# A change to a kernel

A Trainium2 kernel in raw Bass. Each change is traced through the code before it is run; then its result is given, and at the end why.

## The inputs

From the reference program:

~~~python
D_MODEL = 1024
BATCH = 1
SEQ = 512
DEPTH = 2
HEAD_DIM = 64
D_MIX = D_MODEL
DN_HEADS = 6
DN_WIDTH = DN_HEADS * HEAD_DIM
FX_HEADS = 6
FX_WIDTH = FX_HEADS * HEAD_DIM
POOL_GROUPS = 4
POOL_WIDTH = D_MIX - DN_WIDTH - FX_WIDTH
POOL_GROUP_DIM = POOL_WIDTH // POOL_GROUPS
POOL_WINDOWS = (2, 4, 8, 16)
CONV_WIDTH = 4
DN_CHUNK = 64
FX_BLOCK = 128
D_FF = 2816
N_EXPERTS = 8
TOP_K = 2
D_FF_EXPERT = 1536
N_DENSE = (DEPTH + 1) // 2
N_MOE = DEPTH // 2
EPS = 1e-6
N_IN = 4 * DN_WIDTH + 2 * DN_HEADS + 3 * FX_WIDTH + FX_HEADS + POOL_WIDTH
F32 = jnp.float32
DEPTH_2 = 1
CHUNK = 64
N_MEM = 256
A_HEADS = 8
A_HEAD_DIM = 64
A_WIDTH = A_HEADS * A_HEAD_DIM
DECAY_LORA = 64
AAA_LORA = 64
GATE_LORA = 128
LNX_EPS = 64e-5
B_BLOCKS = 8
B_WIDTH = 512
B_BLOCK_DIM = B_WIDTH // B_BLOCKS
B_CONV = 4
LRU_C = 8.0
X_HEADS = 4
X_HEAD_DIM = D_MODEL // X_HEADS
FFN_CONV = 3
NORM_EPS = 1e-6
RWKV_COLS = 3 * A_WIDTH + DECAY_LORA + AAA_LORA + GATE_LORA
_drawn_inputs = setup_inputs
def setup_inputs(seed=0):
    out = dict(first_inputs(seed))
    for name, value in second_inputs(seed + 1).items():
        if name != "x":
            out[name + "_2"] = value
    return out
def setup_inputs(seed=0):
    import zlib
    import numpy as np
    out = dict(_drawn_inputs(seed))
    spreads = {}
    factors = {'fx_qnorm': 3.849,
     'fx_knorm': 3.444,
     'b_in_2': 2.725,
     'k_k_2': 8.0,
     'k_a_2': 3.254,
     'lnx_g_2': 4.09,
     'lnx_b_2': 8.0,
     'conv_b_b_2': 3.892,
     'b_rg_a_2': 8.0,
     'b_rg_x_2': 8.0,
     'norm_x_g_2': 8.0,
     'norm_mem_g_2': 7.849,
     'ffn_conv_b_2': 33.618,
     'norm_ffn_g_2': 8.0}
    for name, (base, spread) in spreads.items():
        noise = np.random.default_rng([zlib.crc32(name.encode()), seed]).standard_normal(out[name].shape)
        drawn = base * np.exp(spread * noise) if base else spread * noise
        out[name] = __import__('jax').numpy.asarray(drawn.astype(out[name].dtype))
    for name, factor in factors.items():
        out[name] = (out[name] * factor).astype(out[name].dtype)
    return out
~~~

## The kernel

This version passes the check below. Parts that the changes do not touch are left out, as marked.

~~~python
import math
from contextlib import ExitStack
import concourse.bass as bass
from concourse import mybir
F32 = mybir.dt.float32
F32R = mybir.dt.float32r
ALU = mybir.AluOpType
ACT = mybir.ActivationFunctionType
AX = mybir.AxisListType
P = 128
T = 512
D = 1024
DT = D // P
TT = T // P
HD = 64
CH = 64
# ... lines 17 to 23 left out
        self.nc, self.ins, self.out = nc, ins, out
# ... lines 25 to 39 left out
    def sem(self, name):
        s = self.m.free_sems.pop() if self.m.free_sems else self.nc.alloc_semaphore(f"{name}_{self.what}_{len(self.sems)}")
        self.sems.append(s)
        return s
# ... lines 44 to 59 left out
def row_params(m):
    rows, i = [], m.ins
    def vectors(names, ap, n, width=P, twice=False):
        src = ap.rearrange("(k p) -> k p", p=width)
        rows.append((names, src, n // width, width, twice))
# ... lines 65 to 86 left out
def setup_phase(m, persist):
# ... lines 88 to 90 left out
    stages = -(-total // P)
    m.early = Early(m, EARLY_AT)
    m.ident = persist.sb("ident", [P, P])
    m.ones = persist.sb("ones", [P, P])
    m.pair_ones = persist.sb("pair_ones", [P, P])
    m.params = persist.sb("params", [P, stages * P])
    m.xT = persist.sb("xT", [P, DT, T])
# ... lines 98 to 100 left out
    m.act_lo = persist.sb("act_lo", [P, DT, T], F32R)
    m.eps = persist.sb("eps", [P, 1])
    mask_buffers(m, persist)
    with Phase(m, "setup") as ph:
        stage = ph.sb("stage", [P, stages, P])
# ... lines 106 to 112 stand in the diff
            for v, name in enumerate(names):
                m.columns[name] = at + v * n
            done = 0
            while done < len(names) * n:
                k = min(len(names) * n - done, P - at % P)
                for o in (0, HD) if twice else (0,):
                    places.append((at // P, at % P, k, o, width, src[done:done + k, :]))
                at += k
                done += k
        @block.gpsimd
        def _(pool):
            pool.memset(stage[:, :, :], 0.0).then_inc(zeroed, 1)
            pool.memset(m.ident[:, :], 0.0).then_inc(const, 1)
            pool.memset(m.ones[:, :], 1.0).then_inc(const, 1)
            pool.memset(m.eps[:, :], EPS).then_inc(const, 1)
            pool.memset(m.pair_ones[:, :], 0.0).then_inc(const, 1)
            pool.wait_ge(const, 4)
            pool.memset(m.pair_ones[0:HD, 0:HD], 1.0).then_inc(const, 1)
            pool.memset(m.pair_ones[HD:P, HD:P], 1.0).then_inc(const, 1)
# ... lines 132 to 167 stand in the diff
class Norm:
    def __init__(self, m, ph, ps, x, gain, hi, lo, nt=DT, n=T, full=None):
        self.m, self.x, self.gain, self.hi, self.lo, self.nt, self.n = m, x, gain, hi, lo, nt, n
        self.sq = full if full is not None else ph.sb("sq", [P, nt, n])
        self.rstd = ph.sb("rstd", [P, n])
        self.sums = ps[:, 0, 0:n]
        self.squared, self.summed, self.root, self.done, self.rounded = (
# ... lines 175 to 189 left out
    def scale(self, dve):
        dve.wait_ge(self.root, 2)
        for k in range(self.nt):
            dve.scalar_tensor_tensor(out=self.sq[:, k, :], in0=self.x[:, k, :], scalar=col(self.m, self.gain, k), in1=self.rstd[:, :],
                                     op0=ALU.mult, op1=ALU.mult).then_inc(self.done, 1)
    def round_tiles(self, act):
        for k in range(self.nt):
            act.wait_ge(self.done, k + 1)
            act.activation(self.hi[:, k, :], self.sq[:, k, :], ACT.Copy).then_inc(self.rounded, 1)
    def rest_tiles(self, dve):
        for k in range(self.nt):
            dve.wait_ge(self.rounded, k + 1)
            dve.tensor_tensor(self.lo[:, k, :], self.sq[:, k, :], self.hi[:, k, :].bitcast(F32), ALU.subtract).then_inc(self.done, 1)
class Deferred:
    def __init__(self, m, ph, ps, x, gain, hi, lo, n=T, full=None, rstd=None, keep=None):
        self.m, self.x, self.gain, self.hi, self.lo, self.n = m, x, gain, hi, lo, n
        self.known = rstd is not None
        self.rstd = rstd if self.known else keep if keep is not None else ph.sb("rstd", [P, n])
        self.hi_done, self.done = ph.sem("x_rounded"), ph.sem("x_split")
# ... lines 209 to 216 left out
    def roots(self, act):
        for k in range(DT):
            act.activation(self.hi[:, k, :], self.x[:, k, :], ACT.Copy, scale=col(self.m, self.gain, k)).then_inc(self.hi_done, 1)
# ... lines 220 to 240 left out
    def scale(self, dve):
        for k in range(DT):
            dve.wait_ge(self.hi_done, k + 1)
            dve.scalar_tensor_tensor(out=self.lo[:, k, :], in0=self.x[:, k, :], scalar=col(self.m, self.gain, k),
                                     in1=self.hi[:, k, :].bitcast(F32), op0=ALU.mult, op1=ALU.subtract).then_inc(self.done, 1)
# ... lines 246 to 250 left out
class Split:
    def __init__(self, ph, tiles, hi, lo):
        self.tiles, self.hi, self.lo = tiles, hi, lo
        self.rounded, self.done = ph.sem("y_rounded"), ph.sem("y_done")
# ... lines 255 to 283 left out
class Early:
    def __init__(self, m, at):
        self.tile = m.nc.alloc_sbuf_tensor_at("early", [P, EARLY], F32, offset=at)
        self.landed, self.sent = m.nc.alloc_semaphore("early_landed"), 0
    def load(self, sp, sources):
        kt, width, at = sources[0].shape[1], sum(src.shape[2] for src in sources), 0
        for src in sources:
# ... lines 291 to 299 left out
        self.after, self.tiles_a_group = after, tiles_a_group
        self.taken, self.base, self.begin = None, None, None
# ... lines 302 to 319 left out
def dense_phase(m, make_jobs, what="dense", first=None, then=None):
    nc = m.nc
    with Phase(m, what) as ph:
# ... lines 323 to 325 left out
        ps = ph.banks()
# ... lines 327 to 329 left out
        jobs = make_jobs(ph, ps, first)
        early_landed = m.early.sent
        block = ph.enter_context(nc.Block())
        group0, land0 = [], []
        g = 0
        at = [[0, 0], [0, 0]]
# ... lines 336 to 348 left out
        def bank(j, k):
# ... lines 350 to 358 left out
        def _(sp):
            for j, job in enumerate(jobs):
                def body(i, k, j=j, job=job):
# ... lines 362 to 365 left out
                    for q in range(2):
# ... lines 367 to 370 left out
                        for src in sources[:job.loads[0]] if q == 0 else sources[job.loads[0]:]:
                            width = src.shape[2]
# ... lines 373 to 382 left out
            def _(pool):
                first.add_up(pool)
# ... lines 385 to 432 left out
        def _(dve):
            dve.nop().then_inc(split, 4)
            dve.nop().then_inc(taken, 2)
            def rest_unit(j, i, k, halves=(0, 1)):
                slot, unit, _ = place(j, i, k)
                for q in halves:
                    dve.wait_ge(rounded, unit * 2 + (q + 1))
                    dve.tensor_tensor(jobs[j].view(w_lo[slot], q), raw_view(j, i, k, q), jobs[j].view(w_hi[slot], q).bitcast(F32),
                                      ALU.subtract).then_inc(split, 1)
            def empty(j, i, k):
                dve.wait_ge(full, i * 2 + (group0[j] + k + 3))
                dve.wait_ge(taken, i * 2 + (group0[j] + k + 2))
                jobs[j].dve(dve, i * 2 + k, bank(j, k), i * 2 + (k + 1)).then_inc(taken, 1)
            walk(dve, rest_unit, empty, first and first.scale, first and first.rest_tiles, first and first.root_ready)
        @block.tensor
        def _(pe):
            pe.nop().then_inc(full, 2)
            for j, job in enumerate(jobs):
                def body(i, k, j=j, job=job):
# ... lines 452 to 454 left out
                    for f in range(job.nf):
# ... lines 456 to 459 left out
                        out = ps[:, bank(j, k) + f, 0:job.n]
                        for t in range(job.kt):
                            x_hi, x_lo = job.hi[:, t, :], job.lo[:, t, :]
                            if begins and f == 0:
                                if j == 0 and first:
                                    pe.wait_ge(first.done, first.ready(t))
# ... lines 466 to 479 left out
def swiglu_jobs(m, ph, ps, buffers, norm, gate, up, down, ft, first):
# ... lines 481 to 484 left out
    def act(eng, g, b, n, src=None, func=ACT.Silu):
        if src is None:
            eng.wait_ge(scaled, n)
        eng.activation(s[:, :], s[:, :] if src is None else src, func).then_inc(silu_done, 1)
        eng.wait_ge(h_done, n)
        eng.activation(hid_hi[:, bass.ds(g, 1), :], h[:, :], ACT.Copy).then_inc(h_rounded, 1)
# ... lines 491 to 504 left out
    def dve_down(eng, g, b, n):
        dst = m.xT[:, bass.ds(g * nf, nf), :]
        return eng.tensor_tensor(dst, dst, ps[:, b:b + nf, :], ALU.add)
    return [Job(ft, 2, load, m.act_hi, m.act_lo, dve, act),
            Job(DT // nf, nf, load_down, hid_hi, hid_lo, dve_down, kt=ft, after=first)]
def ffn_phase(m, then):
    gate, up, down = m.ins["ffn_gate"][0], m.ins["ffn_up"][0], m.ins["ffn_down"][0]
    half = 11
    def jobs(ph, ps, norm):
        buffers, jobs = swiglu_buffers(ph, half), []
        for s in range(2):
            f = slice(s * half * P, (s + 1) * half * P)
            jobs += swiglu_jobs(m, ph, ps, buffers, norm, gate[:, f], up[:, f], down[f, :], half, 2 * s)
        return jobs
    dense_phase(m, jobs, "ffn", norm_of(m, "norm2_0"), then)
def mask_buffers(m, persist):
    m.eye = persist.sb("eye", [P, CH])
    m.upto = persist.sb("upto", [P, CH])
    m.before = persist.sb("before", [P, CH])
    m.never = persist.sb("never", [P, TT * CH])
    m.level = persist.sb("level", [P, 6, CH])
# ... lines 526 to 531 stand in the diff
        nonlocal n
        n += 1
        ins.then_inc(done, 1)
        pool.wait_ge(done, n)
    def keep(view, base, pattern, mult, op=ALU.is_ge, fill=0.0):
        step(pool.affine_select(out=view, in_=view, compare_op=op, fill=fill, base=base, pattern=pattern,
                                channel_multiplier=mult))
    halves = (slice(0, CH), slice(CH, P))
    for mask, base in ((m.upto, 0), (m.before, -1)):
        step(pool.memset(mask[:, :], 1.0))
        for half in halves:
            keep(mask[half, :], base, [[1, CH]], -1)
    step(pool.memset(m.never[:, :], 0.0))
    step(pool.memset(m.eye[:, :], 0.0))
    for half in halves:
        keep(m.never[half, :], 0, [[0, TT], [1, CH]], -1, fill=-1e30)
        keep(m.eye[half, :], 0, [[-1, CH]], 1, op=ALU.not_equal, fill=1.0)
    for l in range(6):
        b = 1 << l
        blocks = CH // (2 * b)
        mask = m.level[:, l, :]
        step(pool.memset(mask, 1.0))
        for half in halves:
# ... lines 555 to 565 stand in the diff
    pass
def chunk_phase(m, r):
    nc = m.nc
    H, pairs = r.heads, r.heads // 2
    L = 6
    with Phase(m, "chunk") as ph:
# ... lines 572 to 574 left out
        ps = ph.banks()
        formed, masked = ph.sem("formed"), ph.sem("masked")
# ... lines 577 to 582 left out
        block = ph.enter_context(nc.Block())
# ... lines 584 to 589 left out
        def place(s, out, bank, t):
            return ps[rows(out), 2 * s + bank, t * CH:(t + 1) * CH]
# ... lines 592 to 601 left out
        def _(pool):
            for l in range(L):
                for p in range(pairs):
                    if l == 0:
                        pool.wait_ge(formed, n_forms * p + 1)
                    else:
                        pool.wait_ge(p1_full, step_of(l - 1, p))
                    if l == 1:
                        pool.wait_ge(xt_new, p + 1)
                        pool.wait_ge(nt_swapped, p + 1)
                    pool.tensor_tensor(nb[:, p], nt[:, p], eight(m.level[:, l, :]), ALU.mult).then_inc(masked, 1)
        @block.tensor
        def _(pe):
            def form(s, p, lhs, rhs, done):
# ... lines 616 to 618 left out
                last.then_inc(done, 1)
            def first_level(p):
                pe.wait_ge(masked, p + 1)
# ... lines 622 to 768 left out
        ps = ph.banks()
        u_full, u_new, s_full, s_dec, s_new = (ph.sem(s) for s in ("u_full", "u_new", "s_full", "s_dec", "s_new"))
        held = ph.sb("held", [P, pairs, HD])
        block = ph.enter_context(nc.Block())
# ... lines 773 to 828 left out
        ps = ph.banks()
        begun, full, kept = ph.sem("begun"), ph.sem("full"), ph.sem("kept")
        block = ph.enter_context(nc.Block())
# ... lines 832 to 856 left out
        def _(dve):
            for p in range(pairs):
                dve.wait_ge(full, p + 1)
                y = r.y_t[:, p, :].rearrange("p (t h n) -> p h t n", t=TT, h=2)
                new = ps[:, 2 * p:2 * p + 2, 0:TT * CH].rearrange("p h (t n) -> p h t n", t=TT)
                if r.decayed:
                    dve.tensor_copy(y, new).then_inc(kept, 1)
                else:
                    dve.tensor_tensor(y, y, new, ALU.add).then_inc(kept, 1)
def turn_part(m, ph, ps, pairs, n=T, banks=8):
    nt = n // P
    tiles = [(src, dst, tile) for src, dst, k in pairs for tile in range(k)]
    turned, kept = ph.sem("turned"), ph.sem("kept")
    def tensor(pe):
        for k, (src, _, tile) in enumerate(tiles):
# ... lines 872 to 877 left out
        for k, (_, dst, tile) in enumerate(tiles):
# ... lines 879 to 885 left out
        block = ph.enter_context(m.nc.Block())
        @block.tensor
        def _(pe):
            turn.tensor(pe)
        @block.vector
        def _(dve):
            turn.vector(dve)
def plain_job(m, w, first, groups, nf, dst, hi=None, lo=None, **more):
# ... lines 894 to 901 left out
    return Job(groups, nf, load, hi if hi is not None else m.act_hi, lo if lo is not None else m.act_lo, dve, n=more.get("n", T))
def add_job(m, w, ps, nf=2):
    def load(g):
        return two_loads(k_major(w), g * (nf * P), nf)
    def dve(eng, g, b, n):
        dst = m.xT[:, bass.ds(g * nf, nf), :]
# ... lines 908 to 914 left out
def woven_phase(m, what, make_groups, first, make_aside):
    nc = m.nc
    with Phase(m, what) as ph:
# ... lines 918 to 920 left out
        ps = ph.banks()
# ... lines 922 to 926 left out
        block = ph.enter_context(nc.Block())
        halves = [(g, k) for g in range(len(groups)) for k in range(2)]
        N = len(halves)
        bank = lambda g: 4 * (g % 2)
        early_landed = m.early.sent
        landed_by, total = [], [0, 0, 0]
        for h, (g, _) in enumerate(halves):
# ... lines 934 to 936 left out
        def _(sp):
            aside.sync(sp)
            for h, (g, k) in enumerate(halves):
# ... lines 940 to 944 left out
                for src in groups[g].sources:
                    width = src.shape[2]
                    sp.dma_start(raw[h % 3][:, :, at:at + width], src[:, k * HALF:(k + 1) * HALF, :]).then_inc(landed[h % 3], 16)
                    at += width
                assert at == COLS
        @block.gpsimd
        def _(pool):
            norm.add_up(pool)
            aside.gpsimd(pool)
        @block.scalar
        def _(act):
            def round_half(h):
                if h < N:
# ... lines 958 to 963 left out
                    act.activation(w_hi[h % 2][:, :, :], raw[h % 3][:, :, :], ACT.Copy).then_inc(rounded, 1)
# ... lines 965 to 974 left out
        def _(dve):
# ... lines 976 to 983 left out
            for h in range(N):
# ... lines 985 to 988 left out
                if k:
                    dve.wait_ge(full, h + 1)
                    aside.start(dve, g)
                    groups[g].evict(dve, bank(g)).then_inc(taken, 1)
                aside.vector(dve, h)
        @block.tensor
        def _(pe):
            for h, (g, k) in enumerate(halves):
# ... lines 997 to 999 left out
                for f in range(3):
                    out = ps[:, bank(g) + f, :]
                    for t in range(HALF):
                        x = k * HALF + t
                        if g == 0 and f == 0:
                            pe.wait_ge(norm.done, norm.ready(x))
# ... lines 1006 to 1015 left out
def dn_aside(m, ph, ps, taken, l, mix, s, r, fx):
# ... lines 1017 to 1028 left out
    ratio, width = ph.sb("ratio", [P, 2, 16]), ph.sb("width", [P, 2])
    (tap, conv, silu, squared, summed, logged, rooted, normed) = (
        ph.sem(n) for n in ("tap", "conv", "silu", "squared", "summed", "logged", "rooted", "normed"))
    (fsquared, fsummed, flogged, frooted, fnormed) = (
        ph.sem(n) for n in ("fsquared", "fsummed", "flogged", "frooted", "fnormed"))
# ... lines 1034 to 1039 stand in the diff
        sp.dma_start(pool_w[:, :, :], m.ins["pool_w"][l].rearrange("(j k) c d -> (k c) j d", k=2)).then_inc(landed, 16)
    def gpsimd(pool):
        n = 0
        pool.memset(eps_q[:, :], HD * EPS).then_inc(consts, 1)
        for j, o, win in groups:
            pool.memset(width[o:o + HD, j:j + 1], 1.0 / win).then_inc(consts, 1)
# ... lines 1046 to 1051 left out
        pool.memset(r.lhs_rows[0:HD, :], 0.0).then_inc(rows_done, 1)
        pool.wait_ge(consts, CONSTS)
        pool.wait_ge(rows_done, 1)
        pool.memset(r.rhs_rows[:, :], 0.0).then_inc(rows_done, 1)
        pool.wait_ge(rows_done, 2)
        pool.memset(fx.k_even[HD:P, :], 0.0).then_inc(rows_done, 1)
        pool.wait_ge(rows_done, 3)
        pool.memset(r.lhs_rows[R, :], 1.0).then_inc(rows_done, 1)
        pool.memset(r.rhs_rows[32:38, :], 1.0).then_inc(rows_done, 1)
        pool.memset(r.rhs_rows[F, :], 1.0).then_inc(rows_done, 1)
# ... lines 1062 to 1067 stand in the diff
        pool.wait_ge(f_dve, 3)
        pool.tensor_scalar(fx.k_even[F, :], kb[F, 2], -1.0, None, ALU.mult).then_inc(rows_done, 1)
        pool.tensor_copy(r.rhs_rows[96:102, :], kb[F, 2]).then_inc(rows_done, 1)
        pool.wait_ge(rows_done, ROWS)
        pool.tensor_scalar(fx.q_even[HD:P, :], r.rhs_rows[HD:P, :], r.row_of_head[HD:P, 0:1], None, ALU.mult).then_inc(rows_done, 1)
# ... lines 1073 to 1086 left out
    def keep(act, n, dst, p, bank=7):
        act.wait_ge(turned, n)
        act.activation(dst[:, :, p * P:(p + 1) * P], ps[:, bank, :].rearrange("p (t n) -> p t n", t=TT), ACT.Copy).then_inc(kept, 1)
# ... lines 1090 to 1093 left out
    def scalar(act, h):
# ... lines 1095 to 1130 left out
        if h == 9:
# ... lines 1132 to 1134 left out
            for n, (j, o, _) in enumerate(groups):
                act.wait_ge(p_full, n + 1)
                act.activation(xp[o:o + HD, j, :], ps[o:o + HD, 3 + 4 * (n % 2), :], ACT.Copy,
# ... lines 1138 to 1144 left out
        if h == 11:
            keep(act, 1, r.a_tok, 0)
            head_log(act, 0, 0)
            head_log(act, 0, 1)
            keep(act, 2, r.bd_tok, 0)
# ... lines 1150 to 1200 left out
    def step(dve, ins):
        steps[0] += 1
        ins.then_inc(pooled, 1)
        dve.wait_ge(pooled, steps[0])
    def means(dve, j):
        src, into, other = xp[:, j], spare[:, 0], spare[:, 1]
        for k in range(2 * j + 2):
# ... lines 1208 to 1211 left out
            src, into, other = into, other, into
# ... lines 1213 to 1288 left out
    def turn(pe, src, p, bank=7):
# ... lines 1290 to 1359 left out
def forget_attention_part(m, ph, ps, r, fx, masked):
# ... lines 1361 to 1365 left out
        ph.sem(s) for s in ("v_turned", "v_kept", "even_copied", "even_own", "odd_own", "odd_keys"))
    scored, causal, topped, exped, inverse, normed, turned, kept, out_full, out_kept = (
        ph.sem(s) for s in ("scored", "causal", "topped", "exped", "inverse", "normed", "turned", "kept", "out_full", "out_kept"))
# ... lines 1369 to 1498 left out
def dn_core_phase(m, layer, r, fx, then):
    nc = m.nc
    pairs, L = 3, 6
    with Phase(m, "core") as ph:
# ... lines 1503 to 1506 left out
        ps = ph.banks()
        own_0, own_1, own_2, formed, masked = (ph.sem(s) for s in ("own_0", "own_1", "own_2", "formed", "masked"))
# ... lines 1509 to 1518 left out
        block = ph.enter_context(nc.Block())
# ... lines 1520 to 1709 left out
        def _(sp):
            m.early.load(sp, then)
# ... lines 1712 to 1848 left out
            r.last = s.sb("last", [P, 3, NCH])
# ... lines 1850 to 1878 left out
def router_phase(m, prob, chosen, x_tok):
    nc = m.nc
    E = EXPERTS
    gain = "norm2_1"
    with Phase(m, "router") as ph:
# ... lines 1884 to 1891 left out
        ps = ph.banks()
# ... lines 1893 to 1896 left out
        block = ph.enter_context(nc.Block())
        pieces = [(t, half) for t in range(TT) for half in range(2)]
        @block.sync
        def _(sp):
            sp.dma_start(w[:, :, :], k_major(m.ins["router"][0])).then_inc(landed, 16)
        @block.gpsimd
        def _(pool):
            pool.memset(lower[:, :, :, :], 1.0).then_inc(lower_done, 1)
            pool.wait_ge(lower_done, 1)
            pool.affine_select(out=lower[:, :, :, :], in_=lower[:, :, :, :], compare_op=ALU.is_ge, fill=0.0, base=-1,
                               pattern=[[0, TT], [1, E], [-1, E]], channel_multiplier=0).then_inc(lower_done, 1)
        @block.scalar
        def _(act):
# ... lines 1910 to 1921 left out
            def keep(some):
                for n in some:
                    t, half = pieces[n]
                    act.wait_ge(turned, n + 1)
                    act.activation(x_tok[:, t, half * BANK:(half + 1) * BANK], ps[:, 2 + n % 5, :], ACT.Copy,
                                   scale=rstd_tok[:, t:t + 1]).then_inc(kept, 1)
# ... lines 1928 to 1967 left out
            def step(ins):
                nonlocal n
                n += 1
                ins.then_inc(v_done, 1)
                dve.wait_ge(v_done, n)
# ... lines 1973 to 2012 left out
def items_phase(m, prob, chosen, x_tok, x_rows, place, lists, table, slots, spare, piece):
    nc = m.nc
    E, N = EXPERTS, ITEM_COLS
    assert ITEMS <= N
    with Phase(m, "items") as ph:
# ... lines 2018 to 2021 left out
        chosen_t, prob_t, run, one, nth = (ph.sb(n, [P, T]) for n in ("chosen_t", "prob_t", "run", "one", "nth"))
        tiles, more, begin, end = (ph.sb(n, [P, 1]) for n in ("tiles", "more", "begin", "end"))
        mine, before, shift = (ph.sb(n, [P, N]) for n in ("mine", "before", "shift"))
        ps = ph.banks()
        counted, turned, v_done, nth_full, ended, made, stored = (
            ph.sem(s) for s in ("counted", "turned", "v_done", "nth_full", "ended", "made", "stored"))
        block = ph.enter_context(nc.Block())
# ... lines 2029 to 2031 left out
        def _(pool):
            pool.iota(ints[:, :], [[1, P]], base=1, channel_multiplier=0).then_inc(counted, 1)
            pool.iota(more_ints[:, :, :], [[0, 4], [1, QUAD]], base=P + 1, channel_multiplier=0).then_inc(counted, 1)
            pool.iota(rows_i[:, :], [[1, N]], base=0, channel_multiplier=0).then_inc(counted, 1)
            pool.iota(first_i[:, :], [[0, 1]], base=0, channel_multiplier=1).then_inc(counted, 1)
            pool.iota(own_i[:, :, :], [[P, TT], [0, N]], base=0, channel_multiplier=1).then_inc(counted, 1)
        @block.sync
        def _(sp):
            for t in range(TT):
                sp.dma_start(x_rows[t * P:(t + 1) * P, :], x_tok[:, t, :]).then_inc(stored, 16)
            sp.wait_ge(stored, 16 * TT)
# ... lines 2043 to 2067 left out
            def step(ins):
                nonlocal n
                n += 1
                ins.then_inc(v_done, 1)
                dve.wait_ge(v_done, n)
# ... lines 2073 to 2114 left out
def experts_phase(m, x_rows, y_rows, place, lists, table, slots, spare, piece, then):
    nc = m.nc
    PAIRS = 3
    A, B = 2 * PAIRS, 4
# ... lines 2119 to 2121 left out
    SLOT_A, SLOT_B = DT * BANK, 6 * BANK
# ... lines 2123 to 2128 left out
    with Phase(m, "experts") as ph:
# ... lines 2130 to 2142 left out
        ps = ph.banks()
# ... lines 2144 to 2153 left out
        block = ph.enter_context(nc.Block())
# ... lines 2155 to 2162 left out
        def _(sp):
            def load(i, v, e):
                c = v % U
                for q in range(2):
                    ring = (2 * v + q) % RING
                    sp.wait_ge(raw_used, i * (2 * U) + (2 * v + q + 1))
                    if c < A:
                        dst = raw[ring][:, :].rearrange("p (o k n) -> p o k n", o=1, k=DT // 2)
# ... lines 2171 to 2173 left out
                    else:
                        half, part = down_units[c - A]
                        dst = raw[ring][:, 0:SLOT_B // 2].rearrange("p (o k n) -> p o k n", o=1, k=3)
# ... lines 2177 to 2357 left out
        def _(pe):
# ... lines 2359 to 2380 left out
            with pe.Fori(0, items(pe)) as i:
# ... lines 2382 to 2389 left out
                def rest_of_slots(v, x, first, begin, end):
                    kt = DT if v < A else 6
                    bank = 4 + (v % 2 if v < A else down_units[v - A][0])
# ... lines 2393 to 2464 left out
class SideTiles:
    def __init__(self, m, gain, rstd, weights, rows, at):
# ... lines 2467 to 2472 left out
        self.stage = [place(f"side_out{q}", [P, T], at + 2 * size + q * T * 4) for q in range(2)]
        self.landed, self.stored = ([m.nc.alloc_semaphore(f"{n}{q}") for q in range(2)] for n in ("side_landed", "side_stored"))
# ... lines 2475 to 2486 left out
    def tensor(self, pe, ps, n, steps=range(DT)):
# ... lines 2488 to 2497 left out
    def keep(self, act, ps, n):
        act.wait_ge(self.full, n + 1)
        if n >= 2:
            act.wait_ge(self.stored[n % 2], 16 * (n // 2))
        act.activation(self.stage[n % 2][:, :], ps[:, 6 + n % 2, :], ACT.Copy).then_inc(self.kept, 1)
# ... lines 2503 to 2505 left out
def rg_part(m, ph, ps, px, py, hi, lo):
# ... lines 2507 to 2509 left out
    xb, ga, gx, mult = (ph.sb(n, [P, N, T]) for n in ("xb", "ga", "gx", "mult"))
    lam, neg = ph.sb("lam", [P, N]), ph.sb("neg", [P, N])
    gelu, out, landed, conv, lam_a, lam_v, full, sig, v_done, a_done = (
        ph.sem(s) for s in ("gelu", "out", "landed", "conv", "lam_a", "lam_v", "full", "sig", "v_done", "a_done"))
    lam_cols = m.params[:, m.columns["lru_lambda"]:m.columns["lru_lambda"] + N]
    def sync(sp):
        for w, src in ((wa, "w_rg_a_2"), (wx, "w_rg_x_2")):
            sp.dma_start(w[:, :, :], i[src][0].rearrange("(j k) c d -> (k c) j d", k=2)).then_inc(landed, 16)
    bank = lambda n: n % 6
# ... lines 2519 to 2580 left out
        def step(ins):
            nonlocal n
            n += 1
            ins.then_inc(v_done, 1)
            dve.wait_ge(v_done, n)
# ... lines 2586 to 2619 left out
        ps = ph.banks()
        rg = rg_part(m, ph, ps, px, py, hi, lo)
        shift = rw_shift_part(m, ph, rw)
        block = ph.enter_context(m.nc.Block())
        @block.sync
        def _(sp):
            rg.sync(sp)
            side.load(sp, 0)
            side.load(sp, 1)
            lora.load(sp)
            for n in range(5):
                side.load(sp, n + 2)
                side.store(sp, n)
        @block.gpsimd
        def _(pool):
            side.weigh(pool)
            for n in range(5):
                side.scale(pool, n)
        @block.tensor
        def _(pe):
            side.tensor(pe, ps, 0, range(0, 3))
            for n in range(4):
                rg.tensor(pe, n)
                side.tensor(pe, ps, 0, range(3 + n, 4 + n))
            for n in range(4, 8):
                rg.tensor(pe, n)
            side.tensor(pe, ps, 0, range(7, 8))
            for n in range(1, 5):
                side.tensor(pe, ps, n)
        @block.scalar
        def _(act):
            rg.scalar(act, lambda act, n: side.keep(act, ps, n))
            shift.scalar(act)
        @block.vector
        def _(dve):
            rg.start(dve)
            shift.vector(dve)
            rg.vector(dve)
class LoraWeights:
    def __init__(self, m, at):
# ... lines 2660 to 2662 left out
        self.landed = m.nc.alloc_semaphore("lora_landed")
# ... lines 2664 to 2668 left out
def rw_lora_phase(m, rw, ld, a, g, lora):
    nc = m.nc
    with Phase(m, "rw_lora") as ph:
        wa, wg, landed = lora.wa, lora.wg, lora.landed
        ps = ph.banks()
        full, kept, scaled = (ph.sem(s) for s in ("full", "kept", "scaled"))
        block = ph.enter_context(nc.Block())
        @block.tensor
        def _(pe):
            pe.wait_ge(landed, 48)
            for n in range(12):
                q, j = n // 4, n % 4
                cols = slice(j * P, (j + 1) * P)
                if n >= 8:
                    pe.wait_ge(kept, n - 7)
                lhs, rhs = ((wa[0:HD, cols], rw[0:HD, 12, :]), (wa[HD:P, cols], rw[HD:P, 12, :]), (wg[:, cols], rw[:, 13, :]))[q]
                pe.matmul(ps[:, n % 8, :], lhs, rhs, start=True, stop=True).then_inc(full, 1)
        @block.scalar
        def _(act):
            for n in range(12):
                q, j = n // 4, n % 4
                act.wait_ge(full, n + 1)
                if q == 2:
                    act.activation(g[:, j, :], ps[:, n % 8, :], ACT.Copy).then_inc(kept, 1)
                else:
                    dst, name = ((ld, "w0"), (a, "a0"))[q]
                    act.activation(dst[:, j, :], ps[:, n % 8, :], ACT.Sigmoid, bias=col(m, name, j)).then_inc(kept, 1)
        @block.vector
        def _(dve):
            for j in range(4):
                dve.wait_ge(kept, j + 1)
                dve.tensor_scalar(ld[:, j, :], ld[:, j, :], -math.exp(-0.5), None, ALU.mult).then_inc(scaled, 1)
# ... lines 2701 to 2707 left out
        ps = ph.banks()
        v_done, a_done, summed = (ph.sem(s) for s in ("v_done", "a_done", "summed"))
        block = ph.enter_context(nc.Block())
# ... lines 2711 to 2714 left out
        def _(sp):
            side.load(sp, 7)
            for n in (5, 6):
                side.store(sp, n)
        @block.gpsimd
        def _(pool):
            for n in (5, 6):
                side.scale(pool, n)
        @block.scalar
        def _(act):
            act.wait_ge(v_done, N)
            act.activation(sq[:, :, :], kk[:, :, :], ACT.Square).then_inc(a_done, 1)
            act.wait_ge(v_done, LENGTHS)
            act.activation(sq[:, :, :], sq[:, :, :], ACT.Ln, scale=2.0 ** 30).then_inc(a_done, 1)
            act.wait_ge(a_done, 2)
            act.activation(sq[:, :, :], sq[:, :, :], ACT.Exp, scale=-0.5).then_inc(a_done, 1)
            for n in (5, 6):
                side.keep(act, ps, n)
        @block.tensor
        def _(pe):
            side.tensor(pe, ps, 5, range(0, 5))
            pe.wait_ge(a_done, 1)
            for j in range(N):
                pe.matmul(ps[:, j, :], m.pair_ones[:, :], sq[:, j, :], start=True, stop=True).then_inc(summed, 1)
            side.tensor(pe, ps, 5, range(5, 8))
            side.tensor(pe, ps, 6)
            pe.wait_ge(v_done, STEPS)
            for j in range(N):
                pe.matmul(ps[:, j, :], m.pair_ones[:, :], sq[:, j, :], start=True, stop=True).then_inc(summed, 1)
# ... lines 2744 to 2746 left out
            def step(ins):
                nonlocal n
                n += 1
                ins.then_inc(v_done, 1)
                dve.wait_ge(v_done, n)
# ... lines 2752 to 2773 left out
    scanned, before, a_done, v_done = (ph.sem(s) for s in ("scanned", "before", "a_done", "v_done"))
# ... lines 2775 to 2783 left out
        def step(ins):
            nonlocal n
            n += 1
            ins.then_inc(v_done, 1)
            dve.wait_ge(v_done, n)
# ... lines 2789 to 2805 left out
def rw_scale_and_turn_phase(m, rw, ld, kk, b, bd, kd, v, r, side):
    N = 4
    with Phase(m, "rw_scale") as ph:
        ps = ph.banks()
        scale = rw_scale_part(m, ph, rw, ld, kk, b, bd, kd, r.last)
        turned, kept = ph.sem("turned"), ph.sem("kept")
        block = ph.enter_context(m.nc.Block())
# ... lines 2813 to 2816 left out
        def _(sp):
            side.store(sp, 7)
            for q in range(2):
                sp.wait_ge(side.stored[q], 4 * 16)
        @block.gpsimd
        def _(pool):
            side.scale(pool, 7)
# ... lines 2824 to 2836 left out
        def _(act):
            scale.scalar(act)
            side.keep(act, ps, 7)
            for n, (_, dst, j, _) in enumerate(tiles):
                act.wait_ge(turned, n + 1)
                act.activation(dst[:, :, j * P:(j + 1) * P], ps[:, n % 6, :].rearrange("p (t n) -> p t n", t=TT),
                               ACT.Copy).then_inc(kept, 1)
        @block.vector
        def _(dve):
            scale.vector(dve)
# ... lines 2847 to 2852 left out
        ps = ph.banks()
        v_done, a_done, summed, eps_done = (ph.sem(s) for s in ("v_done", "a_done", "summed", "eps_done"))
        block = ph.enter_context(nc.Block())
        @block.sync
        def _(sp):
            m.early.load(sp, then)
        @block.gpsimd
        def _(pool):
            pool.memset(lnx_eps[:, :], 64e-5).then_inc(eps_done, 1)
        @block.tensor
        def _(pe):
            for j in range(N):
                pe.matmul(ps[:, j, :], m.pair_ones[:, :], y[:, j, :], start=True, stop=True).then_inc(summed, 1)
            pe.wait_ge(a_done, 1)
            for j in range(N):
                pe.matmul(ps[:, N + j, :], m.pair_ones[:, :], sq[:, j, :], start=True, stop=True).then_inc(summed, 1)
        @block.scalar
        def _(act):
            act.wait_ge(v_done, 1)
            act.activation(sq[:, :, :], y[:, :, :], ACT.Square).then_inc(a_done, 1)
            act.wait_ge(summed, 2 * N)
            act.wait_ge(eps_done, 1)
            act.activation(sq[:, :, :], ps[:, N:2 * N, :], ACT.Ln, scale=1.0 / HD, bias=lnx_eps[:, 0:1]).then_inc(a_done, 1)
            act.wait_ge(a_done, 2)
            act.activation(sq[:, :, :], sq[:, :, :], ACT.Exp, scale=-0.5).then_inc(a_done, 1)
            act.wait_ge(v_done, 2 + 2 * N + 1)
            act.activation(hi[:, :, :], y[:, :, :], ACT.Copy).then_inc(a_done, 1)
# ... lines 2880 to 2882 left out
            def step(ins):
                nonlocal n
                n += 1
                ins.then_inc(v_done, 1)
                dve.wait_ge(v_done, n)
# ... lines 2888 to 2915 left out
def second_mixer(m):
# ... lines 2917 to 2920 left out
    with Phase(m, "rstd") as top:
# ... lines 2922 to 2936 left out
            r.last = s.sb("last", [P, 4, NCH])
# ... lines 2938 to 2954 left out
        with Phase(m, "merge") as s:
            h_hi, h_lo = s.sb("h_hi", [P, DT, T], F32R), s.sb("h_lo", [P, DT, T], F32R)
            ga, gb = s.sb("ga", [P, DT, T]), s.sb("gb", [P, DT, T])
            def jobs(ph, ps, norm):
# ... lines 2959 to 3011 left out
def memory_phase(m, mem_t, hi, lo, then):
    nc = m.nc
    M = 2 * P
    with Phase(m, "memory") as ph:
        rows = ph.sb("rows", [P, 2, D])
        ps = ph.banks()
        norm = Norm(m, ph, ps[:, 7:8], mem_t, "norm_mem_g", hi, lo, DT, M)
        landed, turned, kept = ph.sem("landed"), ph.sem("turned"), ph.sem("kept")
        block = ph.enter_context(nc.Block())
        @block.sync
        def _(sp):
            for t in range(2):
                sp.dma_start(rows[:, t, :], m.ins["mem_2"][0, t * P:(t + 1) * P, :]).then_inc(landed, 16)
            m.early.load(sp, then)
        @block.tensor
        def _(pe):
            pe.wait_ge(landed, 32)
            for k in range(DT):
                if k >= 7:
                    pe.wait_ge(kept, k - 6)
                for t in range(2):
                    last = pe.transpose(ps[:, k % 7, t * P:(t + 1) * P], rows[:, t, k * P:(k + 1) * P], m.ident[:, :])
                last.then_inc(turned, 1)
            norm.sum_up(pe)
        @block.vector
        def _(dve):
            for k in range(DT):
                dve.wait_ge(turned, k + 1)
                dve.tensor_copy(mem_t[:, k, :], ps[:, k % 7, 0:M]).then_inc(kept, 1)
            dve.wait_ge(kept, DT)
            norm.scale(dve)
            norm.rest_tiles(dve)
        @block.scalar
        def _(act):
            act.wait_ge(kept, DT)
            norm.roots(act)
            norm.round_tiles(act)
def cross_attention_phase(m, q, k, v_tok, o_t, then):
    nc = m.nc
    H, M = 4, 256
    with Phase(m, "cross") as ph:
        prob, prob_t = ph.sb("prob", [P, TT, M]), ph.sb("prob_t", [P, 2, T])
        top, total = ph.sb("top", [P, TT]), ph.sb("total", [P, TT])
        ps = ph.banks()
        scored, topped, exped, inverse, normed, turned, kept, out_full, out_kept = (
            ph.sem(s) for s in ("scored", "topped", "exped", "inverse", "normed", "turned", "kept", "out_full", "out_kept"))
        block = ph.enter_context(nc.Block())
        @block.sync
        def _(sp):
            m.early.load(sp, then)
# ... lines 3062 to 3186 left out
        ps = ph.banks()
        squared, summed, root, scaled, turned, copied, stored = (
            ph.sem(s) for s in ("squared", "summed", "root", "scaled", "turned", "copied", "stored"))
        block = ph.enter_context(nc.Block())
        pieces = [(half, t) for half in range(2) for t in range(TT)]
        @block.scalar
        def _(act):
            for k in range(DT):
                act.activation(sq[:, k, :], x[:, k, :], ACT.Square).then_inc(squared, 1)
            act.wait_ge(summed, 1)
            act.activation(rstd[:, :], ps[:, 7, :], ACT.Ln, scale=1.0 / D, bias=m.eps[:, 0:1]).then_inc(root, 1)
            act.wait_ge(root, 1)
            act.activation(rstd[:, :], rstd[:, :], ACT.Exp, scale=-0.5).then_inc(root, 1)
            for n, (half, t) in enumerate(pieces):
                act.wait_ge(turned, n + 1)
                act.activation(rows[:, t, half * BANK:(half + 1) * BANK], ps[:, n, :], ACT.Copy).then_inc(copied, 1)
        @block.tensor
        def _(pe):
            for k in range(DT):
                pe.wait_ge(squared, k + 1)
                last = pe.matmul(ps[:, 7, :], m.ones[:, :], sq[:, k, :], start=k == 0, stop=k == DT - 1)
            last.then_inc(summed, 1)
            for n, (half, t) in enumerate(pieces):
                pe.wait_ge(scaled, 4 * half + 4)
                for k in range(4):
                    last = pe.transpose(ps[:, n, k * P:(k + 1) * P], x[:, 4 * half + k, t * P:(t + 1) * P], m.ident[:, :])
                last.then_inc(turned, 1)
        @block.vector
        def _(dve):
            dve.wait_ge(root, 2)
            for k in range(DT):
                dve.scalar_tensor_tensor(out=x[:, k, :], in0=x[:, k, :], scalar=col(m, gain, k), in1=rstd[:, :],
                                         op0=ALU.mult, op1=ALU.mult).then_inc(scaled, 1)
        @block.sync
        def _(sp):
            for n, (half, t) in enumerate(pieces):
                cols = slice(half * BANK, (half + 1) * BANK)
                sp.wait_ge(copied, n + 1)
                sp.dma_start(m.out[0, t * P:(t + 1) * P, cols], rows[:, t, cols]).then_inc(stored, 16)
            sp.wait_ge(stored, 16 * len(pieces))
# ... lines 3227 to 3242 left out
    arrays, ins = {}, {}
# ... lines 3244 to 3246 left out
        ins[name] = nc.dram_tensor(f"in_{name}", a.shape, mybir.dt.from_np(a.dtype), kind="ExternalInput").ap()
# ... lines 3248 to 3250 left out
~~~

## The check

Each version is built for the chip and then run in the instruction-level simulator with its race detector on. The run must end, and the outputs must be finite and agree with the reference within bounds. A version can fail by a data race, a semaphore race, a deadlock, NaN or inf, wrong values, a read of memory that it has not written, or a refusal by the build. The simulator fills memory that was never written with NaN and refuses most reads of bytes that still belong to an earlier tile.

## Change 1, to the kernel above

~~~diff
--- before.py
+++ after.py
@@ -106,7 +106,8 @@
         xs = ph.sb("xs", [P, TT, D])
         ps = ph.banks()
         zeroed, filled, const, masked = ph.sem("zeroed"), ph.sem("filled"), ph.sem("const"), ph.sem("masked")
-        x_landed, turned, copied = ph.sem("x_landed"), ph.sem("turned"), ph.sem("copied")
+        x_landed = [ph.sem(f"x_landed{t}") for t in range(TT)]
+        turned, copied_even, copied_odd = ph.sem("turned"), ph.sem("copied_even"), ph.sem("copied_odd")
         block = ph.enter_context(nc.Block())
         places, at = [], 0
         for names, src, n, width, twice in rows:
@@ -132,36 +133,44 @@
             pool.wait_ge(const, 6)
             pool.affine_select(out=m.ident[:, :], in_=m.ident[:, :], compare_op=ALU.not_equal, fill=1.0, base=0,
                                pattern=[[-1, P]], channel_multiplier=1).then_inc(const, 1)
-            make_masks(m, pool, masked)
+            make_early_masks(m, pool, masked)
         @block.sync
         def _(sp):
-            sp.dma_start(xs[:, :, :], m.ins["x"][0].rearrange("(t p) d -> p t d", p=P)).then_inc(x_landed, 16)
+            for t in range(TT):
+                sp.dma_start(xs[:, t, :], m.ins["x"][0, t * P:(t + 1) * P, :]).then_inc(x_landed[t], 16)
             sp.wait_ge(zeroed, 1)
-            for s, r, k, o, width, src in places:
+            for s, r, k, o, width, src in places[0::2]:
                 sp.dma_start(stage[r:r + k, s, o:o + width], src).then_inc(filled, 16)
             m.early.load(sp, gate_sources(m, 0, slice(0, HALF)))
-        jobs = [("x", k) for k in range(DT)] + [("param", s) for s in range(stages)]
+        jobs = [(m.xT[:, k, :], k, T) for k in range(DT)] + [(m.params[:, s * P:(s + 1) * P], s, P) for s in range(stages)]
         @block.tensor
         def _(pe):
             pe.wait_ge(const, 7)
-            pe.wait_ge(x_landed, 16)
-            for n, (kind, k) in enumerate(jobs):
-                if n >= 8:
-                    pe.wait_ge(copied, n - 7)
-                if kind == "x":
-                    for t in range(TT):
-                        last = pe.transpose(ps[:, n % 8, t * P:(t + 1) * P], xs[:, t, k * P:(k + 1) * P], m.ident[:, :])
-                else:
-                    if k == 0:
-                        pe.wait_ge(filled, 16 * len(places))
-                    last = pe.transpose(ps[:, n % 8, 0:P], stage[:, k, :], m.ident[:, :])
-                last.then_inc(turned, 1)
+            for t in range(TT):
+                pe.wait_ge(x_landed[t], 16)
+                for k in range(DT):
+                    last = pe.transpose(ps[:, k, t * P:(t + 1) * P], xs[:, t, k * P:(k + 1) * P], m.ident[:, :])
+                    if t == TT - 1:
+                        last.then_inc(turned, 1)
+            pe.wait_ge(filled, 16 * len(places))
+            for s in range(stages):
+                pe.wait_ge(copied_odd if s % 2 else copied_even, s // 2 + 1)
+                pe.transpose(ps[:, s, 0:P], stage[:, s, :], m.ident[:, :]).then_inc(turned, 1)
         @block.vector
         def _(dve):
-            for n, (kind, k) in enumerate(jobs):
+            for n in range(0, len(jobs), 2):
+                dst, bank, w = jobs[n]
                 dve.wait_ge(turned, n + 1)
-                dst, w = (m.xT[:, k, :], T) if kind == "x" else (m.params[:, k * P:(k + 1) * P], P)
-                dve.tensor_copy(dst, ps[:, n % 8, 0:w]).then_inc(copied, 1)
+                dve.tensor_copy(dst, ps[:, bank, 0:w]).then_inc(copied_even, 1)
+        @block.scalar
+        def _(act):
+            act.wait_ge(zeroed, 1)
+            for s, r, k, o, width, src in places[1::2]:
+                act.dma_start(stage[r:r + k, s, o:o + width], src).then_inc(filled, 16)
+            for n in range(1, len(jobs), 2):
+                dst, bank, w = jobs[n]
+                act.wait_ge(turned, n + 1)
+                act.activation(dst, ps[:, bank, 0:w], ACT.Copy).then_inc(copied_odd, 1)
 def col(m, name, k=0):
     c = m.columns[name] + k
     return m.params[:, c:c + 1]
@@ -526,6 +535,15 @@
     m.reset = persist.sb("reset", [P, T])
     m.head_rows = persist.sb("head_rows", [P, 3 * P])
     m.causal = persist.sb("causal", [P, P])
+def make_early_masks(m, pool, done):
+    pool.memset(m.reset[:, :], 1.0).then_inc(done, 1)
+    pool.memset(m.head_rows[:, :], 1.0).then_inc(done, 1)
+    pool.wait_ge(done, 2)
+    pool.memset(m.reset[:, :].rearrange("p (c t) -> p c t", t=CH)[:, :, 0:1], 0.0).then_inc(done, 1)
+    for base, step, mult in ((0, 1, -HD), (HD - 1, -1, HD)):
+        pool.affine_select(out=m.head_rows[:, :], in_=m.head_rows[:, :], compare_op=ALU.is_ge, fill=0.0, base=base,
+                           pattern=[[step, 3 * P]], channel_multiplier=mult).then_inc(done, 1)
+        pool.wait_ge(done, 4 if base == 0 else 5)
 def make_masks(m, pool, done):
     n = 0
     def step(ins):
@@ -555,11 +573,6 @@
             keep(m.level[half, l, :], 0, [[-2 * b, blocks], [0, 2], [0, b]], 1)
             keep(m.level[half, l, :], b - 1, [[2 * b, blocks], [0, 2], [0, b]], -1)
         step(pool.memset(mask.rearrange("p (j h b) -> p j h b", h=2, b=b)[:, :, 0, :], 0.0))
-    step(pool.memset(m.reset[:, :], 1.0))
-    step(pool.memset(m.reset[:, :].rearrange("p (c t) -> p c t", t=CH)[:, :, 0:1], 0.0))
-    step(pool.memset(m.head_rows[:, :], 1.0))
-    keep(m.head_rows[:, :], 0, [[1, 3 * P]], -HD)
-    keep(m.head_rows[:, :], HD - 1, [[-1, 3 * P]], HD)
     step(pool.memset(m.causal[:, :], 0.0))
     keep(m.causal[:, :], 0, [[-1, P]], 1, fill=-1e30)
 class Rule:
@@ -1034,6 +1047,7 @@
     g_act, g_dve, rows_done, spread, made, turned, kept = (
         ph.sem(n) for n in ("g_act", "g_dve", "rows_done", "spread", "made", "turned", "kept"))
     f_act, f_dve, gated = (ph.sem(n) for n in ("f_act", "f_dve", "gated"))
+    masks_done = ph.sem("masks_done") if l == 0 else None
     consts, landed, pooled, p_full, p_kept = (ph.sem(n) for n in ("consts", "landed", "pooled", "p_full", "p_kept"))
     groups = [(i // 2, (i % 2) * HD, 2 << i) for i in range(4)]
     def sync(sp):
@@ -1062,6 +1076,9 @@
         pool.memset(fx.k_even[96:102, :], 1.0).then_inc(rows_done, 1)
         for o in range(0, P, 32):
             pool.tensor_copy(r.row_of_head[o:o + 32, :], m.ident[o:o + 32, o:o + 6]).then_inc(rows_done, 1)
+        if l == 0:
+            pool.wait_ge(rows_done, 11)
+            make_masks(m, pool, masks_done)
         pool.wait_ge(g_dve, 4)
         pool.tensor_scalar(r.lhs_rows[32:38, :], g[R, :], -1.0, None, ALU.mult).then_inc(rows_done, 1)
         pool.tensor_copy(r.rhs_rows[R, :], g[R, :]).then_inc(rows_done, 1)
~~~

### Trace

1. The diff, hunk by hunk.
- Setup semaphores: `x_landed` becomes four, and `copied` splits into `copied_even` and `copied_odd`.
- Pool in setup calls `make_early_masks(m, pool, masked)`.
- SP loads `xs` in four DMAs and issues `places[0::2]`. ACT issues `places[1::2]`.
- PE goes t-major over banks 0 to 7, then puts stage s in bank s. DVE evicts even jobs and ACT evicts odd jobs.
- `make_early_masks` writes `m.reset` and `m.head_rows`, and those steps leave `make_masks`.
- `dn_aside` gains `masks_done` and, for `l == 0`, a Pool `wait_ge(rows_done, 11)` followed by `make_masks`.

2. Input load. `xs[:, t, :]` is [128, 1024], and `m.ins["x"][0, t * P:(t + 1) * P, :]` is [128, 1024] as well. For t=0 the rows are 0..127, and for t=3 they are 384..511. This is the same mapping as the old `(t p) d -> p t d`. Each DMA has its own semaphore, and PE waits for the full 16 on it. The Trainium skill's DMA page says that only the full 16 means all data landed, and that in-flight DMAs sharing one semaphore can fill each other's counts. One semaphore per DMA avoids that here.

3. Parameter loads. Both queues increment `filled`. Could PE pass early on a mixture of increments? It waits for `16 * len(places)`, which is the sum of all increments from both slices (`0::2` and `1::2` together cover each index once). No subset reaches that total. Both queues wait on `zeroed` before they write `stage`, and the memset increments `zeroed` on completion. Destinations are disjoint: `at` advances by k, and the `twice` pair lands at column offsets 0 and HD. The split creates no overlap, and DMA from ACT is a legal issuing queue.

4. PE over x. `const` reaches 4 after the ident, ones, eps and pair_ones memsets, 6 after the two corner memsets, and 7 after the affine_select. PE waits for 7, so `m.ident` is complete.
- t=0, k=0 writes bank 0 columns 0..127, and k=7 writes bank 7.
- t=2 writes columns 256..383 of every bank.
- t=3, k=0 writes columns 384..511 and sets `turned` to 1. At k=7 it is 8.
The first 8 banks need no eviction wait, because DT is 8 and nothing in this phase used them before. Does a later transpose destroy an earlier t's columns in the same bank? The PSUM page says that first_mm clears bits and not data, and nothing here accumulates. The four column ranges survive.

5. Evictions. Jobs 0..7 are x tiles in banks 0..7, and job 8+s is stage s in bank s.
- DVE: n=0 waits `turned` 1 and reads bank 0. n=2 waits 3. n=6 waits 7, after which `copied_even` is 4. n=8 waits 9.
- ACT: n=1 waits 2 and reads bank 1. n=7 waits 8, after which `copied_odd` is 4. n=9 waits 10.
PE increments `turned` in order, and the Trainium skill's TensorE page states that MATMULs complete in program order. `turned` at n+1 therefore means that all four transposes of bank n are done. Meanwhile PE writes only higher banks, and DVE and ACT hold different banks, so no bank collision arises.

6. s=0 waits `copied_even` 1, which is job 0 on bank 0. s=1 waits `copied_odd` 1, which is job 1 on bank 1. s=2 waits `copied_even` 2, job 2 on bank 2. Does parity hold for jobs 8+s? 8 is even, so yes. Is there a cycle? The copies of x depend only on turned 1..8, all issued before these waits. ACT issues its DMAs before any copy and waits only on `zeroed`, so the `filled` total is reachable.

7. Is `stages` at most 8? The new code drops `% 8`, so nine stages would index outside PSUM. The rows of `row_params` are left out. Nine stages would need more than 1024 parameter columns, each a vector of up to 128 values. The biggest visible class is the FFN convolution at 22 tiles per vector, giving roughly 88 columns with taps and bias. Norm gains over D give 8 columns each and the 512-wide vectors 4 each. A few hundred columns is the plausible size, although the total cannot be formed exactly.

8. Operands. `act.activation(dst, ps[...], ACT.Copy)` reads fp32 PSUM and writes fp32 SBUF, as `keep` does elsewhere. `dst` is `m.xT[:, k, :]` with width 512, or `m.params` with width 128, and the widths in `jobs` match.

9. `make_early_masks`. reset memset gives 1 and head_rows memset gives 2, then a wait for 2. The reset column memset increments next. The first affine_select touches only `head_rows`, already waited for, and brings the count to 4. The wait for 4 needs both the column memset and this select. The second select gives 5 and is waited for. The arguments match the removed calls: base 0, step 1, mult -HD, then base HD-1, step -1, mult HD. The fill and compare agree. The GPSIMD page warns that cores do not order each other between consecutive instructions, and the waits cover each dependent pair.

10. `rows_done` 11 in `dn_aside`. `lhs_rows[0:HD]` gives 1, `rhs_rows` 2, `k_even[HD:P]` 3, `lhs_rows[R]` 4, `rhs_rows[32:38]` 5, `rhs_rows[F]` 6, `k_even[96:102]` 7, and four `row_of_head` copies for o = 0, 32, 64, 96 give 11. Every one of these precedes the wait on the same Pool queue, so the wait is reachable. The printed `wait_ge(rows_done, 1)` after the first memset agrees with no earlier increments.

11. Could the moved `make_masks` hang or upset counts? It starts from n=0 on a fresh `masks_done`, and each step waits only for its own Pool increment. `masks_done` is separate from `rows_done`, so `ROWS` and the `g_dve` waits keep their numbers. It only delays Pool. The masks it writes are persistent buffers, so no phase tile overlaps them. Removing five steps from it alters no external count, since `n` is local.

12. Who reads the masks before they now exist? `m.level` is read in `chunk_phase`. The attention part's semaphore `causal` and the core phase's `formed`/`masked` place the other uses in phases after this one. `reset` and `head_rows`, the two apt to be needed inside the aside, are the ones kept in setup. The aside's DVE, PE and ACT bodies are partly left out, so a reader of `m.upto` or `m.eye` there cannot be excluded on the page. `l == 0` is the first layer's aside, so the second layer and the second mixer come later.

13. Semaphores. Setup has four new names in net, and the aside has one. `ph.sem` takes from `free_sems` first. A total cannot be formed, but growth is small.

14. Weighing. No printed wait is short, no count disagrees and no bank is shared in time. The riskiest new access is PE rewriting banks 0, 1 and up with parameters while two engines evict; `pe.wait_ge(copied_odd if s % 2 else copied_even, s // 2 + 1)` closes it. The residual risks are an unseen early mask reader, which would meet unwritten memory or a race, and the stage count. The forecast is a pass.

Verdict before the run: it passes the check (chance of passing: 87 in 100).

### Result

The version passed the check.

## Why change 1 passed

A near version failed with a data race:

~~~text
RaceCondition: Serialization hazard (Pool instruction with Q7 core 0 writing SBUF partitions 32-47 then Pool instruction with Q7 core 2 writing SBUF partitions 32-47): the earlier instruction is Pool instruction #70 and engine Pool is only synchronized with Pool instructions through #64 when the current instruction issues; two Q7 cores both reading, or both writing, the same 16 SBUF partitions at the same time can corrupt data and hang the Pool engine (seen on trn2 hardware). Make the Pool engine wait for the earlier instruction's completion before it issues the current one.
Earlier instruction:
[cut]
~~~

From that version to this one:

~~~diff
--- before.py
+++ after.py
@@ -1078,4 +1078,5 @@
             pool.tensor_copy(r.row_of_head[o:o + 32, :], m.ident[o:o + 32, o:o + 6]).then_inc(rows_done, 1)
         if l == 0:
+            pool.wait_ge(rows_done, 11)
             make_masks(m, pool, masks_done)
         pool.wait_ge(g_dve, 4)
~~~

The easiest place to break is the Pool queue in `dn_aside`, where `make_masks` now follows the `row_of_head` copies. Q7 cores are counted from an operand's start partition. The copy at `o = 32` therefore has core 0 writing partitions 32-47. The first instruction of `make_masks`, `pool.memset(mask[:, :], 1.0)` on `m.upto`, starts at partition 0 and has core 2 writing partitions 32-47. The tiles differ, yet the partitions are shared by two cores.

`pool.wait_ge(rows_done, 11)` keeps it right. The increments are three waited memsets, then four memsets, then four copies: 11 in all. The wait thus covers every copy.

The near version lacks only that line. Its message names core 0, then core 2, both writing 32-47, with Pool synchronized only through #64. If #64 is the `k_even[HD:P]` memset, whose completion `wait_ge(rows_done, 3)` awaits, the sixth Pool compute instruction after it is the copy at `o = 32`, which fits #70. The message does not name the lines, so this pair is likely rather than certain. The rule comes from the message. The GPSIMD page supports only the lack of a barrier between cores.

Inside `make_masks`, `pool.wait_ge(done, n)` after each instruction protects the accesses starting at 64.

On a chip. No chip run of this version is shown, and a pass in the simulator leaves that open.

The trace in hindsight. The forecast was right, but no step closed the real risk. Step 10 counted 11 correctly and asked only whether the wait "is reachable", not what it protects. Step 9 considered only each "dependent pair"; two independent writes by different cores to the same 16 partitions also need a wait or an explicit drain. Step 14 ranked PSUM bank reuse as the riskiest access.

Step 5 is false in "PE writes only higher banks": during parameter stage 0, PE may write bank 0 while ACT still evicts bank 7. Step 6's waits make that safe.

Step 7's stage count and step 12's absence of an early mask reader rested on left-out lines or a guess; the pass settles both for this check, as it does step 13's semaphore total.

To carry over. When Pool work with full-partition operands is moved behind Pool instructions that start at another partition, check that a completion wait separates them whenever different Q7 cores would write the same 16 partitions, even if the tiles are unrelated.
